# A change to a kernel

A Trainium2 kernel in raw Bass. Each change is traced through the code before it is run; then its result is given, and at the end why.

## The inputs

From the reference program:

~~~python
D_MODEL = 1024
BATCH = 1
SEQ = 256
DEPTH = 2
DEC_BATCH = 1
DEC_SEQ = 64
PAST_LEN = 256
CHUNK = 64
Q_BLOCK = 128
EPS = 1e-6
NEG_INF = -1e30
H_A = 4
DK_A = 32
DV_A = 64
GLA_RANK = 16
GLA_TAU = 16.0
H_D = 4
DK_D = 64
DV_D = 128
H_R = 4
DK_R = 64
DV_R = 64
ROPE_BASE = 10000.0
D_FF = 2816
W_GLA = H_A * DV_A
W_DIFF = H_D * DV_D
W_RET = H_R * DV_R
D_MIX = W_GLA + W_DIFF + W_RET
IN_SPLITS = (GLA_RANK, H_A * DK_A, H_A * DK_A, W_GLA, W_GLA,
             2 * H_D * DK_D, 2 * H_D * DK_D, W_DIFF,
             H_R * DK_R, H_R * DK_R, W_RET, W_RET)
D_IN = 3344
kernel_name = 'hymba_gla_diff_retention_macaron_step'
_drawn_inputs = setup_inputs
def setup_inputs(seed: int = 0) -> dict:
    key = jax.random.key(seed)
    ks = jax.random.split(key, 24)
    f32 = jnp.float32
    def nrm(k, shape, scale):
        return jax.random.normal(k, shape, f32) * scale
    def gain(k, shape):
        return 1.0 + 0.05 * jax.random.normal(k, shape, f32)
    return {
        'x_prompt': nrm(ks[0], (BATCH, SEQ, D_MODEL), 1.0),
        'x_sample': nrm(ks[1], (DEC_BATCH, DEC_SEQ, D_MODEL), 1.0),
        'cache_diff_k': nrm(ks[2], (DEPTH, DEC_BATCH, PAST_LEN, H_D, 2 * DK_D), 1.0),
        'cache_diff_v': nrm(ks[3], (DEPTH, DEC_BATCH, PAST_LEN, H_D, DV_D), 1.0),
        'state_gla': nrm(ks[4], (DEPTH, DEC_BATCH, H_A, DK_A, DV_A), 1.0),
        'state_ret': nrm(ks[5], (DEPTH, DEC_BATCH, H_R, DK_R, DV_R), 1.0),
        'ffn1_norm_pre': gain(ks[6], (DEPTH, D_MODEL)),
        'ffn1_w_up': nrm(ks[7], (DEPTH, D_MODEL, 2 * D_FF), D_MODEL ** -0.5),
        'ffn1_w_down': nrm(ks[8], (DEPTH, D_FF, D_MODEL), D_FF ** -0.5),
        'ffn1_norm_post': gain(ks[9], (DEPTH, D_MODEL)),
        'mix_norm_pre': gain(ks[10], (DEPTH, D_MODEL)),
        'w_in': nrm(ks[11], (DEPTH, D_MODEL, D_IN), D_MODEL ** -0.5),
        'w_gla_a2': nrm(ks[12], (DEPTH, GLA_RANK, H_A * DK_A), GLA_RANK ** -0.5),
        'b_gla_a': nrm(ks[13], (DEPTH, H_A * DK_A), 0.1),
        'gla_norm': gain(ks[14], (DEPTH, H_A, DV_A)),
        'diff_lambda': nrm(ks[15], (DEPTH, 4, DK_D), 0.1),
        'diff_subln': gain(ks[16], (DEPTH, DV_D)),
        'ret_norm': gain(ks[17], (DEPTH, H_R, DV_R)),
        'w_out': nrm(ks[18], (DEPTH, D_MIX, D_MODEL), D_MIX ** -0.5),
        'mix_norm_post': gain(ks[19], (DEPTH, D_MODEL)),
        'ffn2_norm_pre': gain(ks[20], (DEPTH, D_MODEL)),
        'ffn2_w_up': nrm(ks[21], (DEPTH, D_MODEL, 2 * D_FF), D_MODEL ** -0.5),
        'ffn2_w_down': nrm(ks[22], (DEPTH, D_FF, D_MODEL), D_FF ** -0.5),
        'ffn2_norm_post': gain(ks[23], (DEPTH, D_MODEL)),
    }
def setup_inputs(seed=0):
    import zlib
    import numpy as np
    out = dict(_drawn_inputs(seed))
    spreads = {}
    factors = {'diff_lambda': 3.473}
    for name, (base, spread) in spreads.items():
        noise = np.random.default_rng([zlib.crc32(name.encode()), seed]).standard_normal(out[name].shape)
        drawn = base * np.exp(spread * noise) if base else spread * noise
        out[name] = jnp.asarray(drawn.astype(out[name].dtype))
    for name, factor in factors.items():
        out[name] = (out[name] * factor).astype(out[name].dtype)
    return out
~~~

## The kernel

This version passes the check below. Parts that the changes do not touch are left out, as marked.

~~~python
from contextlib import ExitStack
import numpy as np
import concourse.bass as bass
from concourse import mybir
F32 = mybir.dt.float32
F32R = mybir.dt.float32r
U8 = mybir.dt.uint8
ACT = mybir.ActivationFunctionType
ALU = mybir.AluOpType
AX = mybir.AxisListType
P = 128
DEPTH, D, D_FF, D_IN = 2, 1024, 2816, 3344
T_P, T_S, PAST = 256, 64, 256
T = T_P + T_S
KD = D // P
KF = D_FF // P
TOK = (0, 128, 192)
EPS = 1e-6
RANK, H, DK_A, DV_A, DK_D, DV_D, DK_R, DV_R = 16, 4, 32, 64, 64, 128, 64, 64
# ... lines 20 to 23 left out
ROWS = ROW_B + 12
# ... lines 25 to 33 left out
G_F1, G_MIX = 0, KF + KD
G_OUT = G_MIX + N_MIX
G_F2 = G_OUT + N_OUT
# ... lines 37 to 43 stand in the diff
STAT_OF = {"b": 4, "c": 5}
STAT_BANK = {"b": 4, "c": 6}
LEVELS = (128, 64, 32, 16, 8, 4, 2, 1, 0)
SPLITS = DKK + DV + (GV, GV + 1, RV, RV + 1)
ATT = [(h, b) for h in range(H) for b in range(3)]
KEYS = (1, 2, 3)
# ... lines 50 to 52 left out
G_BANK = tuple(v if v < OPENING + 2 else (v - OPENING - 2) % 3 for v in range(N_MIX))
G_PRIOR = tuple(max([w for w in range(v) if G_BANK[w] == G_BANK[v]], default=None) for v in range(N_MIX))
def tile_steps(v, *cuts):
    at = (0,) + cuts + (KD,)
# ... lines 57 to 59 left out
    tile_steps(4, 6)[:1] + [("logit",)] + tile_steps(4, 6)[1:] + P8[5][:1] + [("decay",)] + P8[5][1:] + tile_steps(6) + [("past", 0), ("past", 1), ("rot", 0), ("weight", 0)]
# ... lines 61 to 93 left out
        elif kind in ("tok", "ret_kt"):
# ... lines 95 to 119 left out
        elif kind in ("gla_state", "ret_state"):
            pe.append(kind)
            dve.append(kind)
        elif kind in ("gla_o", "rot", "ret_s", "ret_o"):
# ... lines 124 to 162 left out
def constants():
    parts, at = [], {}
    def add(name, a):
        at[name] = (sum(x.shape[1] for x in parts), a.shape[1])
# ... lines 167 to 203 left out
    mean, pick = np.zeros((P, 8, 44)), np.zeros((P, 8, P))
    for q, (c, w) in ROW_AT.items():
        for h in range(w):
            rows = slice(h * P // w, (h + 1) * P // w)
# ... lines 208 to 221 left out
def build(nc, ins, outs, table_at):
    ctx = ExitStack()
    with ctx:
        def sb(name, shape, dt=F32):
            return ctx.enter_context(nc.sbuf_tensor(name, shape, dt))
        def sem(name):
            return ctx.enter_context(nc.semaphore(name))
# ... lines 229 to 236 left out
        N_PAR = 16 * 10
        NCONST -= 8 * P
        const = sb("const", [P, NCONST])
# ... lines 240 to 246 stand in the diff
        rs = sb("rs", [P, T])
        var = sb("var", [P, 4])
        inv = sb("inv", [P, 4])
        ssum = sb("ssum", [P, T])
# ... lines 251 to 254 left out
        def placer(start):
            here = [start]
            def place(name, shape, dt=F32):
                size = (1 if dt == U8 else 4) * int(np.prod(shape[1:]))
                t = nc.alloc_sbuf_tensor_at(name, shape, dt, offset=here[0])
                here[0] += (size + 31) // 32 * 32
                return t
            return place, here
        place, here = placer(base)
# ... lines 264 to 266 left out
        place, here = placer(region)
# ... lines 268 to 272 left out
        place, here = placer(region)
        x_in = place("x_in", [P, 3, D])
        par_in = place("par_in", [P, P])
        lam_in = place("lam_in", [P, DEPTH, 4, DK_D])
        lam_p = place("lam_p", [P, DEPTH * 2, DK_D])
        place, here = placer(region)
        z0 = here[0]
# ... lines 280 to 287 stand in the diff
        dv_tok = place("dv_tok", [P, 3, H, P])
        gv_tok = place("gv_tok", [P, 3, 256])
        gk_tok = place("gk_tok", [P, 3, P])
        scores = place("scores", [P, H, 4, P])
# ... lines 292 to 294 left out
        kc_t = place("kc_t", [P, H, PAST])
        vc = place("vc", [P, 2, H * P])
        decay = place("decay", [P, T])
        wgt_0 = place("wgt_0", [P, T])
        qk_0 = place("qk_0", [P, 2, T])
# ... lines 300 to 307 stand in the diff
        st_r = place("st_r", [P, 2, 2, DV_R])
# ... lines 309 to 316 stand in the diff
        ps_g, ps_m = ps[:, 0:4, :], ps[:, 4:8, :]
        ps_stat, ps_rs = ps[:, 6, :], ps[:, 7, :]
# ... lines 319 to 323 left out
        def C(name):
            a, n = table_at[name]
            return const[:, a:a + n]
        x_loaded = sem("x_loaded")
# ... lines 328 to 333 stand in the diff
        w_hi, w_lo, w_used = sem("w_hi"), sem("w_lo"), sem("w_used")
        evac = sem("evac")
        x_new = sem("x_new")
        y_norm = sem("y_norm")
        xn_hi, xn_lo = sem("xn_hi"), sem("xn_lo")
        sq_x = sem("sq_x")
        x_sum_hi, x_sum = sem("sum_of_last_squares"), sem("sum_of_squares_of_x")
        x_stat, x_root = sem("mean_square_of_x_replicated"), sem("root_of_mean_square_of_x")
        x_add = sem("x_add")
        ss_mm = sem("ss_mm")
        ss_sqrt = sem("ss_sqrt")
        inv_out = sem("inv_out")
        rs_mm = sem("rs_mm")
        up_mul, silu, prod = sem("gate_scaled"), sem("silu_done"), sem("hidden_product")
        hid_hi, hid_lo = sem("hid_hi"), sem("hid_lo")
        y_sq = sem("y_sq")
        y_acc = sem("y_acc")
        past_in = sem("past_in")
        kv_stored, st_stored = sem("keys_and_values_stored"), sem("states_stored")
        params = sem("params")
        y_stored = sem("y_stored")
        passed = sem("passed")
        x_turn, x_turned, y_turn = sem("x_turned_on_pe"), sem("x_turned_and_copied"), sem("y_turned_on_pe")
        y_rows, y_scaled, y_last = sem("y_rows"), sem("y_rows_scaled"), sem("y_last_rows")
        x_mm = sem("x_mm")
        mem_set = sem("scores_zeroed")
        lam_s = sem("lam_s")
        mix = {k: sem(f"mix_{k}") for k in ("pe", "act", "dve", "pool")}
        place_of = {k: {name: n + 1 for n, name in enumerate(v)} for k, v in MILESTONES.items()}
        reached = {"pe": 0, "act": 0, "dve": 0, "pool": 0}
        def mark(who, instruction, name):
            reached[who] = reached[who] % len(MILESTONES[who]) + 1
            assert place_of[who][name] == reached[who], (who, name, MILESTONES[who][reached[who] - 1])
            instruction.then_inc(mix[who], 1)
# ... lines 368 to 374 left out
        def _(sp):
            def load(l, u, s, src, k):
                sp.wait_ge(w_used, l * UNITS + u + 1)
                sp.dma_start(raw[s][:, 0:k * P].rearrange("p (k c) -> p k c", k=k), src).then_inc(raw_in[s], 16)
# ... lines 379 to 420 left out
        def hi(act, l, u, i=0):
            if u >= UNITS:
                l, u = l + 1, u - UNITS
            if l < DEPTH:
                s, cols = slot(l, u), blocks_of(u) * P
                act.wait_ge(raw_in[s], 16 * i + landed(l, u))
                act.activation(w_h[s][:, 0:cols], raw[s][:, 0:cols], ACT.Copy).then_inc(w_hi, 1)
# ... lines 428 to 435 left out
        def _(pool):
# ... lines 437 to 457 left out
            def qk(l, n):
                cols = slice(0, T_P if LEVELS[n] >= 64 else T)
                after(pool, l, "act", f"weight{n}")
                if n >= 2:
                    after(pool, l, "pe", f"level{n - 2}")
# ... lines 463 to 468 stand in the diff
                sum_x(l, 0)
                if l == 0:
                    for i in range(PIECES):
# ... lines 472 to 477 stand in the diff
                pool.wait_ge(w_used, SLOTS + l * UNITS + U_MIX)
                then_pass(pool)
                pool.dma_start(kc_raw, ins["cache_diff_k"][bass.ds(l, 1), 0].rearrange("a (i p) h d -> p (a i) (h d)", p=P)
# ... lines 481 to 492 stand in the diff
                    if kind == "decay":
                        dist(l, 0)
# ... lines 495 to 505 left out
                    elif kind == "gla_state":
                        after(pool, l, "dve", "gla_state")
                        then_pass(pool)
                        for i, name in enumerate(("prompt", "sample")):
                            pool.dma_start(outs[f"state_gla_{name}"][bass.ds(l, 1), 0].rearrange("a h d v -> (a h d) v"),
                                           st_a[:, i, :]).then_inc(st_stored, 16)
# ... lines 512 to 521 left out
                    elif kind == "ret_state":
                        after(pool, l, "dve", "ret_state")
                        then_pass(pool)
                        for i, name in enumerate(("prompt", "sample")):
                            pool.dma_start(outs[f"state_ret_{name}"][bass.ds(l, 1), 0].rearrange("a (j h) d v -> (a h d) j v", j=2),
                                           st_r[:, i, :, :]).then_inc(st_stored, 16)
# ... lines 528 to 538 left out
        def _(pe):
# ... lines 540 to 570 left out
            def stat_y(l, m):
                pe.wait_ge(y_acc, (l * 3 + m + 1) * (KD - 1) + 2)
                for i in range(3):
                    pe.matmul(ps_stat[:, i:i + 1], ssum[:, TOK[i]:TOK[i] + P], C("ones")[:, 0:1], start=i == 0, stop=False,
                              skip_group_check=True)
                pe.wait_ge(y_sq, (l * 3 + m + 1) * KD)
                for i in range(3):
                    mm = pe.matmul(ps_stat[:, i:i + 1], sq[1][:, TOK[i]:TOK[i] + P], C("ones")[:, 0:1], start=False, stop=True,
                                   skip_group_check=True)
# ... lines 580 to 589 left out
            def ffn(l, u0, g0, norm, n, m):
# ... lines 591 to 615 left out
                if last:
                    pe.wait_ge(evac, l * GROUPS + g0 + KF)
# ... lines 618 to 620 left out
                if last:
                    pe.wait_ge(evac, l * GROUPS + g0 + KF + KD - 1)
                    pe.wait_ge(x_turned, 6)
                    turned(y, Y_BANK, 0, KD - 1, y_turn)
                    pe.wait_ge(evac, l * GROUPS + g0 + KF + KD)
# ... lines 626 to 647 left out
            half_rows = lambda h: slice(64 * (h % 2), 64 * (h % 2) + 64)
            def heads_out(bank, j, sc, v_tok, s0, q0):
                pair = (2 * j, 2 * j + 1)
                out = lambda h: ps[half_rows(h), bank, :]
                v = lambda h, i: v_tok[:, i, h * 64:(h + 1) * 64]
                s = lambda h: sc[:, h, :, :].rearrange("p b c -> p (b c)")
                for h in pair:
                    pe.matmul(out(h)[:, 0:256], v(h, 0), s(h)[:, 256:512], start=True, stop=False, skip_group_check=True)
                for h in pair:
# ... lines 657 to 665 stand in the diff
                    who, name = READER[SHARED[i - 1][0]]
                    after(pe, l, who, f"{name}{SHARED[i - 1][1]}")
                else:
                    pe.wait_ge(evac, l * GROUPS + G_MIX + OPENING)
# ... lines 670 to 676 stand in the diff
                    mark("pe", mm, f"kct{n}")
                elif kind == "logit":
# ... lines 679 to 690 stand in the diff
                        after(pe, l, "pool", f"qk{n}")
                    if n:
                        after(pe, l, "dve", f"score{n - 1}")
# ... lines 694 to 702 left out
                    for tile, at, b in todo:
                        for h in range(H):
# ... lines 705 to 707 left out
                            else:
                                s0 = TOK[tile] + 64 * b
# ... lines 710 to 713 left out
                elif kind == "ketok":
                    after(pe, l, "dve", "k_end")
                    shared_free(l, kind)
                    for i in range(3):
                        mm = pe.transpose(bank3[:, i * P:(i + 1) * P], qk_w[0][:, 1, TOK[i]:TOK[i] + P], C("ident"))
                    mark("pe", mm, "ketok")
                elif kind == "gla_state":
                    after(pe, l, "act", "ketok")
# ... lines 722 to 733 stand in the diff
                        shared_free(l, kind, n)
                    else:
                        after(pe, l, "act", "abs")
                        after(pe, l, "dve", "minus")
                    mark("pe", pe.matmul(ps[:, ROT_BANK[n], 0:T], C("rot"), z[:, RQ + n, :], start=True, stop=True), f"rot{n}")
                elif kind == "ret_s":
# ... lines 740 to 743 left out
                    for at, w, si, ti, st in ((256, 256, 0, 0, True), (0, 128, P, P, False), (128, 128, TOK[2], TOK[2], False)):
                        for hh, bank in ((0, 3), (1, 7)):
                            r = half_rows(hh)
                            mm = pe.matmul(ps[:, bank, at:at + w], k[r, si:si + P], q[r, ti:ti + w], start=st, stop=at == 128,
                                           skip_group_check=True)
# ... lines 749 to 755 left out
                elif kind == "ret_state":
                    after(pe, l, "act", "ret_kt1")
                    after(pe, l, "act", "tok11")
                    shared_free(l, kind)
                    for j in range(2):
                        c = slice(j * P, (j + 1) * P)
# ... lines 762 to 775 stand in the diff
                    mark("pe", pe.matmul(bank3[:, 0:T], C("mean64"), y[:, 6 + n, :], start=True, stop=True), f"ret_mu{n}")
                elif kind == "att_s":
                    h, b = ATT[n]
# ... lines 779 to 795 stand in the diff
                    after(pe, l, *(("act", f"att_t{n - 1}") if n else ("dve", "gla_o1")))
                    for kt in range(KEYS[ATT[n][1]]):
                        p = probs[:, n % 2, kt * P:(kt + 1) * P]
# ... lines 799 to 814 left out
                elif kind == "stat":
# ... lines 816 to 822 left out
                    if n == "a":
                        rows = list(ROW_AT)
# ... lines 825 to 827 left out
                    else:
                        for i in range(3):
                            mm = pe.matmul(ps[:, STAT_BANK[n], T + i:T + i + 1], z[:, STAT_OF[n], TOK[i]:TOK[i] + P], C("head128"), start=True, stop=True,
                                           skip_group_check=True)
                    mark("pe", mm, f"ms_{n}")
                elif kind == "spread":
                    j = HEAD_ORDER.index(n)
                    after(pe, l, "dve", {4: "inv_b", 5: "inv_c"}.get(n, "inv_a"))
# ... lines 836 to 842 stand in the diff
                                           start=True, stop=True)
                    mark("pe", mm, f"spread{n}")
                elif kind == "out":
                    if n == 0:
                        pe.wait_ge(evac, l * GROUPS + G_MIX + N_MIX)
                        after(pe, l, "act", "tok7")
                    opening_step(l, U_OUT, 2, n, HEAD_ORDER, xw_h, xw_l)
            for l in range(DEPTH):
# ... lines 851 to 854 left out
                for kind, *arg in SCHEDULE:
                    if kind == "part":
                        v, k0, k1 = arg
                        if k0 == 0:
                            pe.wait_ge(w_lo, l * UNITS + U_MIX + v + 1)
                            if G_PRIOR[v] is not None:
                                pe.wait_ge(evac, l * GROUPS + G_MIX + G_PRIOR[v] + 1)
# ... lines 862 to 864 left out
                for v in range(OPENING, N_OUT):
                    pe.wait_ge(w_lo, l * UNITS + U_OUT + v + 1)
                    if v >= 6:
                        pe.wait_ge(evac, l * GROUPS + G_OUT + v - 5)
# ... lines 869 to 874 left out
        def _(act):
            act.dma_start(const[:, 0:FIRST], ins["tables"][:, 0:FIRST]).then_inc(x_loaded, 16)
            norms = ("ffn1_norm_pre", "ffn1_norm_post", "mix_norm_pre", "mix_norm_post", "ffn2_norm_pre", "ffn2_norm_post")
            for n, name in enumerate(norms):
                r = n * DEPTH * KD
                act.dma_start(par_in[r:r + DEPTH * KD, :], ins[name].rearrange("l (k p) -> (l k) p", p=P)).then_inc(par_loaded, 16)
            act.dma_start(par_in[ROW_B:ROW_B + DEPTH, :], ins["b_gla_a"]).then_inc(par_loaded, 16)
            act.dma_start(par_in[ROW_GLA:ROW_GLA + 2 * DEPTH, :], ins["gla_norm"].rearrange("l (j h) v -> (l j) (h v)", j=2)
                          ).then_inc(par_loaded, 16)
# ... lines 884 to 890 stand in the diff
            def tile(t, k):
                return t[:, k, :] if isinstance(k, int) else t[:, bass.ds(k, 1), :].rearrange("p a t -> p (a t)")
            def split_hi(l, n, k, src, gain):
                scale = 1.0 if gain is None else gains[l][:, gain, k:k + 1]
                dst = xw_h if gain is None else xn_h
                act.activation(dst[:, k, :], src[:, k, :], ACT.Copy, scale=scale).then_inc(xn_hi, 1)
            def root_x(l, m):
                act.wait_ge(x_stat, l * 3 + m + 1)
                act.activation(sq[0][:, :], ps_stat[:, 0:T], ACT.Sqrt, scale=1.0 / D).then_inc(x_root, 1)
            def root_y(l, m, half):
                act.wait_ge(ss_mm, l * 3 + m + 1)
                act.activation(var[:, 0:3], ps_stat[:, 0:3], ACT.Sqrt, scale=(4.0 if half else 1.0) / D).then_inc(ss_sqrt, 1)
# ... lines 903 to 917 left out
            def y_tile(l, m, i, phase, bank, b, gain, used):
                act.wait_ge(w_used, used)
                act.wait_ge(y_acc, l * 3 * (KD - 1) + (m + (phase * (KD - 1) + 1)))
                act.activation(sq[b][:, :], ps[:, bank, 0:T], ACT.Square).then_inc(y_sq, 1)
                scale = gains[l][:, gain, m:m + 1] if i is None else gains[l][:, gain, bass.ds(m, 1)]
                act.activation(tile(y, m), ps[:, bank, 0:T], ACT.Copy, scale=scale).then_inc(evac, 1)
            def ffn(l, u0, norm, n):
# ... lines 925 to 927 left out
                def up_step(i, q, ahead, late):
# ... lines 929 to 932 left out
                    act.activation(gate[q][:, :], gate[q][:, :], ACT.Silu).then_inc(silu, 1)
# ... lines 934 to 936 left out
                    act.activation(tile(hid_h, v), up[q][:, :], ACT.Copy).then_inc(hid_hi, 1)
# ... lines 938 to 960 left out
                if last:
                    for hf in range(2):
                        act.wait_ge(x_turn, hf + 1)
                        for i in range(3):
                            r, c = half(i, hf)
                            act.activation(x_out[:, r, c], ps[:, X_BANK[2 * i + hf], :], ACT.Copy).then_inc(x_turned, 1)
# ... lines 967 to 974 left out
            def mixer_step(l, kind, n):
                bank3 = ps[:, 3, :]
                rows3 = bank3[:, 0:3 * P].rearrange("p (i c) -> p i c", i=3)
# ... lines 978 to 986 left out
                elif kind == "logit":
                    after(act, l, "pe", "logit")
                    mark("act", act.activation(wgt[0][:, :], ps[:, 7, 0:T], ACT.Abs, bias=smalls[l][:, C_BIAS:C_BIAS + 1]), "abs")
                    act.drain()
                    act.activation(wgt[0][:, :], wgt[0][:, :], ACT.Exp, scale=-1.0)
                    act.drain()
# ... lines 993 to 1008 left out
                elif kind == "gla_keys":
                    mark("act", act.activation(q_s[:, :], decay[:, T_P:T], ACT.Exp, scale=1.0 / 16), "from_start")
                    for i, t in enumerate((T_P - 1, T - 1)):
                        act.activation(tiny[:, i:i + 1], decay[:, t:t + 1], ACT.Copy, scale=1.0 / 16)
                        act.activation(tiny[:, 2 + i:3 + i], decay[:, t:t + 1], ACT.Exp, scale=1.0 / 16)
                    act.drain()
                    after(act, l, "pool", "qk6")
                    act.activation(wgt[0][:, 0:T_P], decay[:, 0:T_P], ACT.Exp, scale=-1.0 / 16, bias=tiny[:, 0:1])
# ... lines 1017 to 1026 stand in the diff
                    after(act, l, "dve", f"att_max{n}")
                    for m in range(2 if b < 2 else 1):
                        p = probs[:, s, m * keys:(m + 1) * keys]
                        i = act.activation(p, p, ACT.Exp, bias=tiny[:, 8 + 2 * s + m:9 + 2 * s + m],
                                           accum_out=tiny[:, 12 + 2 * s + m:13 + 2 * s + m])
                    mark("act", i, f"att_e{n}")
                elif kind == "att_t":
                    keys = KEYS[ATT[n][1]]
# ... lines 1035 to 1044 left out
                elif kind == "squares":
                    act.drain()
# ... lines 1047 to 1054 left out
                elif kind == "root":
                    dst, src = (root_a, bank3[0:44, 0:T]) if n == "a" else (var_h[:, STAT_OF[n] - 4, :], ps[:, STAT_BANK[n], T:T + 3])
                    after(act, l, "pe", f"ms_{n}")
# ... lines 1058 to 1064 stand in the diff
                elif kind == "ahead":
                    for v in (4, 5):
                        hi(act, l, U_OUT + v)
# ... lines 1068 to 1098 left out
            for hf in range(2):
                r, c = half(2, hf)
                act.wait_ge(y_turn, hf + 1)
                act.activation(x_in[:, r, c], ps[:, Y_BANK[4 + hf], :], ACT.Copy, scale=inv[:, 2:3]).then_inc(y_scaled, 1)
# ... lines 1103 to 1108 left out
        def _(dve):
            dve.sem_inc(y_acc, 2)
            for k in range(KD):
                if k == 2:
                    dve.wait_ge(par_mm, 1)
                    rows = ps_m[:, 2, 0:ROWS]
# ... lines 1115 to 1256 left out
            def rows_out(l, m):
# ... lines 1258 to 1261 left out
                for hf in range(2):
                    dve.wait_ge(y_turn, hf + 1)
                    for i in range(2):
                        r, c = half(i, hf)
                        dve.scalar_tensor_tensor(x_out[:, r, c], ps[:, Y_BANK[2 * i + hf], :], inv[:, i:i + 1], x_out[:, r, c],
                                                 ALU.mult, ALU.add).then_inc(y_rows, 1)
            def mixer_step(l, kind, n):
                bank3 = ps[:, 3, :]
# ... lines 1270 to 1273 left out
                elif kind == "decay":
                    dve.drain()
                    after(dve, l, "act", "softplus")
                    dve.tensor_tensor(qk_w[0][:, 1, :], qk_w[0][:, 0, :], wgt[0][:, :], ALU.subtract)
                    dve.drain()
# ... lines 1279 to 1283 left out
                elif kind == "level":
# ... lines 1285 to 1289 left out
                    elif n == 1:
                        dve.drain()
# ... lines 1292 to 1295 left out
                    else:
                        dve.drain()
# ... lines 1298 to 1308 left out
                elif kind == "gla_keys":
                    after(dve, l, "act", "from_start")
                    mark("dve", dve.tensor_tensor(q_s[:, :], q_s[:, :], z[:, GQ, T_P:T], ALU.mult), "q_start")
                    after(dve, l, "act", "to_end")
                    after(dve, l, "pe", "level6")
# ... lines 1314 to 1324 stand in the diff
                    after(dve, l, "pe", f"gla_o{n}")
                    mark("dve", dve.tensor_copy(y[:, n, :], ps[:, 5 + n, 0:T]), f"gla_o{n}")
                elif kind == "att_s":
                    h, b = ATT[n]
                    keys, s = KEYS[b] * P, n % 2
# ... lines 1330 to 1338 left out
                    dve.drain()
                    mark("dve", dve.tensor_reduce(tiny[:, 8 + 2 * s:8 + 2 * s + maps], pr, axis=AX.X, op=ALU.max, negate=True),
                         f"att_max{n}")
                elif kind == "att_a":
                    b, s = ATT[n][1], n % 2
                    keys = KEYS[b] * P
# ... lines 1345 to 1349 left out
                    dve.drain()
                    if b < 2:
                        p1 = probs[:, s, keys:2 * keys]
                        dve.tensor_scalar(p1, p1, inv_p[:, 1:2], smalls[l][:, C_LAM:C_LAM + 1], ALU.mult, ALU.mult)
                        dve.drain()
# ... lines 1355 to 1358 left out
                elif kind == "rot":
                    zt, t = z[:, RQ + n, :], y[:, 7, :]
                    after(dve, l, "pe", f"rot{n}")
                    dve.drain()
                    dve.tensor_tensor(t, ps[:, ROT_BANK[n], 0:T], C("sin"), ALU.mult)
                    dve.tensor_tensor(zt, zt, C("cos"), ALU.mult)
                    dve.drain()
                    mark("dve", dve.tensor_tensor(zt, zt, t, ALU.add), f"rot{n}")
                elif kind == "ret_dec":
                    dve.drain()
# ... lines 1369 to 1379 left out
                elif kind == "ret_state":
                    after(dve, l, "pe", "ret_state")
                    for j in range(2):
                        for hh in range(2):
                            r = slice(64 * hh, 64 * hh + 64)
# ... lines 1385 to 1391 stand in the diff
                    after(dve, l, "pe", f"ret_o{n}")
                    mark("dve", dve.tensor_copy(y[:, 6 + n, :], bank3[:, 0:T]), f"ret_o{n}")
                elif kind == "ret_mu":
                    dve.drain()
                    after(dve, l, "pe", f"ret_mu{n}")
                    mark("dve", dve.tensor_tensor(y[:, 6 + n, :], y[:, 6 + n, :], bank3[:, 0:T], ALU.subtract), f"ret_xc{n}")
                elif kind == "root":
# ... lines 1399 to 1404 stand in the diff
                        i = dve.tensor_tensor(inv_2[32:44, :], inv_a[32:44, :], inv_2[32:44, :], ALU.subtract)
                    else:
                        i = dve.reciprocal(inv_h[:, STAT_OF[n] - 4, :], var_h[:, STAT_OF[n] - 4, :])
                    mark("dve", i, f"inv_{n}")
                elif kind == "spread":
# ... lines 1410 to 1413 left out
                    i = dve.scalar_tensor_tensor(y[:, n, :], y[:, n, :], smalls[l][:, gains_at[n]:gains_at[n] + 1],
                                                 ps[:, 4 + HEAD_ORDER.index(n) % 2, 0:T], ALU.mult, ALU.mult)
# ... lines 1416 to 1422 stand in the diff
                elif kind == "ahead":
                    for v in (4, 5):
                        lo(dve, l, U_OUT + v)
            for l in range(DEPTH):
# ... lines 1427 to 1433 left out
                def z_tile(v):
                    src = ps[:, G_BANK[v], 0:T]
# ... lines 1436 to 1446 stand in the diff
                    lambda_final()
                for v in (6, 7):
# ... lines 1449 to 1466 left out
                dve.wait_ge(evac, l * GROUPS + G_OUT + N_OUT)
# ... lines 1468 to 1482 left out
def kernel(**inputs):
# ... lines 1484 to 1489 left out
    arrays, ins, outs = {}, {}, {}
    for name in _INS + ["tables", "masks"]:
        a = _np.ascontiguousarray(tables if name == "tables" else masks if name == "masks" else inputs[name])
        arrays[f"in_{name}_dram"] = a
        ins[name] = nc.dram_tensor(f"in_{name}_dram", a.shape, _mybir.dt.from_np(a.dtype), kind="ExternalInput").ap()
    for name, shape in _OUTS.items():
        outs[name] = nc.dram_tensor(f"out_{name}_dram", shape, F32, kind="ExternalOutput").ap()
# ... lines 1497 to 1499 left out
~~~

## The check

Each version is built for the chip and then run in the instruction-level simulator with its race detector on. The run must end, and the outputs must be finite and agree with the reference within bounds. A version can fail by a data race, a semaphore race, a deadlock, NaN or inf, wrong values, a read of memory that it has not written, or a refusal by the build. The simulator fills memory that was never written with NaN and refuses most reads of bytes that still belong to an earlier tile.

## Change 1, to the kernel above

~~~diff
--- before.py
+++ after.py
@@ -37,7 +37,8 @@
 GROUPS = G_F2 + KF + KD
 GQ, GK, GV, RQ, RK, RV, GR, RG = 0, 1, 2, 4, 6, 8, 22, 24
 DQ, DKK, DV = (10, 13, 16, 19), (11, 14, 17, 20), (12, 15, 18, 21)
-NZ = 26
+NZ = 22
+PLACE = [sum(j not in DQ for j in range(i)) for i in range(26)]
 W_IN_TILE = (0, 1, 2, 3, 18, 19, 20, 21, 22, 23, 6, 10, 14, 7, 11, 15, 8, 12, 16, 9, 13, 17, 4, 5, 24, 25)
 ROW_AT = {0: (0, 2), 1: (2, 2), 6: (4, 2), 7: (6, 2), 2: (8, 1), 3: (9, 1)}
 HEAD_ORDER = (2, 3, 4, 5, 0, 1, 6, 7)
@@ -240,7 +241,7 @@
         pick = sb("pick", [P, 8, P], F32R)
         mask = sb("mask", [P, (6 + 2) * 96], U8)
         par = sb("par", [P, DEPTH, PARAMS])
-        a2 = sb("a2", [RANK, DEPTH, P])
+        a2 = sb("a2", [P, DEPTH, P])
         lam_e = sb("lam_e", [P, DEPTH * 2])
         gains = [par[:, l, 0:6 * KD].rearrange("p (a k) -> p a k", a=6) for l in range(DEPTH)]
         smalls = [par[:, l, 6 * KD:PARAMS] for l in range(DEPTH)]
@@ -280,8 +281,8 @@
         z = place("z", [P, NZ, T])
         xw_h = nc.alloc_sbuf_tensor_at("xw_h", [P, KD, T], F32R, offset=z0)
         xw_l = nc.alloc_sbuf_tensor_at("xw_l", [P, KD, T], F32R, offset=z0 + 4 * KD * T)
-        scores_r = nc.alloc_sbuf_tensor_at("scores_r", [P, H, 4, P], F32, offset=z0 + 4 * DQ[3] * T)
-        assert 4 * P * H <= (NZ - DQ[3]) * T and 2 * KD <= DQ[2]
+        scores_r = nc.alloc_sbuf_tensor_at("scores_r", [P, H, 4, P], F32, offset=z0 + 4 * PLACE[DV[2]] * T)
+        assert 4 * P * H <= (NZ - PLACE[DV[2]]) * T and 2 * KD <= PLACE[DKK[3]]
         rv_tok = place("rv_tok", [P, 3, 256])
         rk_tok = place("rk_tok", [P, 3, 256])
         dk_tok = place("dk_tok", [P, 3, H, P])
@@ -300,8 +301,10 @@
         alr = ssum_x
         wgt = [wgt_0, ssum]
         qk_w = [qk_0, sq_2[:, :].rearrange("p (a t) -> p a t", a=2)]
-        s0_a = place("s0_a", [P, DV_A])
-        s0_r = place("s0_r", [P, 2, DV_R])
+        s0_a = place("s0_a", [P, 2, P])
+        s0_r = place("s0_r", [P, 2, P])
+        qz0 = here[0]
+        qz = place("qz", [P, 2, 2, T])
         q_s = place("q_s", [P, T_S])
         q_r = place("q_r", [P, 2, T_S])
         st_a = place("st_a", [P, 2, DV_A])
@@ -309,8 +312,8 @@
         tiny = place("tiny", [P, 32])
         var_h = place("var_h", [P, 2, 3])
         inv_h = place("inv_h", [P, 2, 3])
-        root_a, inv_a = z[0:44, DQ[2], :], z[0:44, DKK[2], :]
-        inv_2 = nc.alloc_sbuf_tensor_at("inv_2", [P, T], F32R, offset=z0 + 4 * DV[2] * T)
+        root_a, inv_a = qz[0:44, 0, 0, :], qz[0:44, 0, 1, :]
+        inv_2 = nc.alloc_sbuf_tensor_at("inv_2", [P, T], F32R, offset=qz0)
         assert here[0] <= nc.sbuf_usable_end, (here[0], nc.sbuf_usable_end)
         kc_raw = scores[:, :, :, :].rearrange("p h b c -> p (h b c)")[:, 0:2 * H * P].rearrange("p (i c) -> p i c", i=2)
         ps = ctx.enter_context(nc.psum_tensor("ps", [P, 8, 512], F32))
@@ -328,6 +331,7 @@
         par_loaded, lam_loaded = sem("parameters_loaded"), sem("lambda_and_a2_loaded")
         tables_loaded = sem("tables_loaded")
         pick_loaded = sem("pick_loaded")
+        zeroed = sem("a2_and_pick_zeroed")
         masks_loaded = sem("masks_loaded")
         par_mm = sem("par_mm")
         raw_in = [sem(f"raw_in{s}") for s in range(SLOTS)]
@@ -463,6 +467,8 @@
                 w = wgt[n % 2][:, cols].rearrange("p (o t) -> p o t", o=1)
                 mark("pool", pool.tensor_tensor(qk_w[n % 2][:, :, cols], z[:, GQ:GQ + 2, cols], w.broadcast_to([P, 2, w.shape[2]]),
                                                 ALU.mult), f"qk{n}")
+            pool.memset(a2[:, :, :], 0.0).then_inc(zeroed, 1)
+            pool.memset(pick[:, :, :].bitcast(F32), 0.0).then_inc(zeroed, 1)
             for v in range(2):
                 lo(pool, 0, v)
             for l in range(DEPTH):
@@ -472,6 +478,7 @@
                         pool.wait_ge(w_used, SLOTS + 8 + 5 * i)
                         a, b = FIRST + i * (NCONST - FIRST) // PIECES, FIRST + (i + 1) * (NCONST - FIRST) // PIECES
                         pool.dma_start(const[:, a:b], ins["tables"][:, a:b]).then_inc(tables_loaded, 16)
+                    pool.wait_ge(zeroed, 2)
                     pool.dma_start(pick[0:44, :, :].rearrange("p a b -> p (a b)"), ins["tables"][0:44, NCONST:]).then_inc(pick_loaded, 16)
                     pool.wait_ge(w_used, SLOTS + 8 + 5 * PIECES)
                     pool.dma_start(mask[:, :], ins["masks"]).then_inc(masks_loaded, 16)
@@ -481,12 +488,22 @@
                                ).then_inc(past_in, 16)
                 pool.dma_start(vc[:, :, :], ins["cache_diff_v"][bass.ds(l, 1), 0].rearrange("a (i p) h d -> p (a i) (h d)", p=P)
                                ).then_inc(past_in, 16)
-                pool.dma_start(s0_a[:, :], ins["state_gla"][bass.ds(l, 1), 0].rearrange("a h d v -> (a h d) v")
-                               ).then_inc(past_in, 16)
-                pool.dma_start(s0_r[:, :, :], ins["state_ret"][bass.ds(l, 1), 0].rearrange("a (j h) d v -> (a h d) j v", j=2)
-                               ).then_inc(past_in, 16)
                 add_y(l, 0)
                 sum_x(l, 1)
+                pool.memset(s0_a[:, :, :], 0.0)
+                pool.memset(s0_r[:, :, :], 0.0).then_inc(zeroed, 1)
+                pool.wait_ge(zeroed, 3 + l)
+                for h in range(H):
+                    pool.dma_start(s0_a[32 * h:32 * h + 32, h // 2, 64 * (h % 2):64 * (h % 2) + 64], ins["state_gla"][l, 0, h]
+                                   ).then_inc(past_in, 16)
+                for hh in range(2):
+                    pool.dma_start(s0_r[64 * hh:64 * hh + 64, :, 64 * hh:64 * hh + 64],
+                                   ins["state_ret"][l, 0].rearrange("(j h) d v -> h d j v", j=2)[hh]).then_inc(past_in, 16)
+                for b in range(2):
+                    pool.memset(qz[64:128, b, 0, :], 0.0)
+                    pool.memset(qz[0:64, b, 1, :], 0.0)
+                pool.memset(gk_tok[0:64, 2, :], 0.0)
+                pool.memset(rk_tok[0:64, 2, :], 0.0)
                 pool.memset(near[:, :, :], 0.0)
                 for kind, *arg in SCHEDULE:
                     n = arg[0] if arg else None
@@ -657,9 +674,7 @@
                     pe.matmul(out(h)[:, 128:256], v(h, 1), s(h)[:, 0:128], start=False, stop=False, skip_group_check=True)
                 for h in pair:
                     pe.matmul(out(h)[:, 256:320], v(h, 2), s(h)[:, 192:256], start=False, stop=False, skip_group_check=True)
-                for h in pair:
-                    mm = pe.matmul(out(h)[:, 256:320], s0(h), q0(h), start=False, stop=True, skip_group_check=True)
-                return mm
+                return pe.matmul(ps[:, bank, 256:320], s0[:, j, :], q0, start=False, stop=True, skip_group_check=True)
             def shared_free(l, kind, n=""):
                 i = SHARED.index((kind, n))
                 if i:
@@ -670,7 +685,7 @@
             def mixer_step(l, kind, n):
                 bank3 = ps[:, 3, :]
                 if kind == "past":
-                    pe.wait_ge(past_in, (l + 1) * 64)
+                    pe.wait_ge(past_in, l * 128 + 32)
                     pe.wait_ge(evac, l * GROUPS + G_MIX + OPENING + n + 1)
                     for h in range(H):
                         mm = pe.transpose(ps_m[:, n, h * P:(h + 1) * P], kc_raw[:, n, h * P:(h + 1) * P], C("ident"))
@@ -679,12 +694,12 @@
                     pe.wait_ge(evac, l * GROUPS + G_MIX + 1)
                     if l == 0:
                         pe.wait_ge(lam_loaded, 32)
-                    mark("pe", pe.matmul(ps[:, 7, 0:T], a2[:, l, :], alr[0:RANK, :], start=True, stop=True), "logit")
+                    mark("pe", pe.matmul(ps[:, 7, 0:T], a2[:, l, :], alr[:, :], start=True, stop=True), "logit")
                 elif kind == "tok":
                     pe.wait_ge(evac, l * GROUPS + G_MIX + SPLITS[n] + 2)
                     shared_free(l, kind, n)
                     for i in range(3):
-                        mm = pe.transpose(bank3[:, i * P:(i + 1) * P], z[:, SPLITS[n], TOK[i]:TOK[i] + P], C("ident"))
+                        mm = pe.transpose(bank3[:, i * P:(i + 1) * P], z[:, PLACE[SPLITS[n]], TOK[i]:TOK[i] + P], C("ident"))
                     mark("pe", mm, f"tok{n}")
                 elif kind == "level":
                     if n < 8:
@@ -722,12 +737,12 @@
                     after(pe, l, "dve", "score8")
                     for i in range(2):
                         pe.matmul(ps[:, 4, 0:256], gk_tok[:, i, :], gv_tok[:, i, :], start=i == 0, stop=i == 1)
-                    mark("pe", pe.matmul(ps[:, 4, 256:512], gk_tok[64:128, 2, :], gv_tok[64:128, 2, :], start=True, stop=True,
+                    mark("pe", pe.matmul(ps[:, 4, 256:512], gk_tok[:, 2, :], gv_tok[:, 2, :], start=True, stop=True,
                                          skip_group_check=True), "gla_state")
                 elif kind == "gla_o":
                     after(pe, l, "act", "placed")
-                    rows = lambda h: slice(h * 32, h * 32 + 32)
-                    mark("pe", heads_out(5 + n, n, scores, gv_tok, lambda h: s0_a[rows(h), :], lambda h: q_s[rows(h), :]), f"gla_o{n}")
+                    pe.wait_ge(past_in, (l + 1) * 128)
+                    mark("pe", heads_out(5 + n, n, scores, gv_tok, s0_a, q_s[:, :]), f"gla_o{n}")
                 elif kind == "rot":
                     pe.wait_ge(evac, l * GROUPS + G_MIX + RQ + n + 2)
                     if n >= 2:
@@ -762,14 +777,13 @@
                         for i in range(2):
                             pe.matmul(bank3[:, 2 * j * P:(2 * j + 1) * P], rk_tok[:, i, c], rv_tok[:, i, c], start=i == 0, stop=i == 1,
                                       skip_group_check=True)
-                        mm = pe.matmul(bank3[:, (2 * j + 1) * P:(2 * j + 2) * P], rk_tok[64:128, 2, c], rv_tok[64:128, 2, c],
+                        mm = pe.matmul(bank3[:, (2 * j + 1) * P:(2 * j + 2) * P], rk_tok[:, 2, c], rv_tok[:, 2, c],
                                        start=True, stop=True, skip_group_check=True)
                     mark("pe", mm, "ret_state")
                 elif kind == "ret_o":
                     after(pe, l, "dve", f"ret_s{n}")
                     shared_free(l, kind, n)
-                    mark("pe", heads_out(3, n, scores_r, rv_tok, lambda h: s0_r[half_rows(h), h // 2, :],
-                                         lambda h: q_r[half_rows(h), h // 2, :]), f"ret_o{n}")
+                    mark("pe", heads_out(3, n, scores_r, rv_tok, s0_r, q_r[:, n, :]), f"ret_o{n}")
                 elif kind == "ret_mu":
                     after(pe, l, "dve", f"ret_o{n}")
                     shared_free(l, kind, n)
@@ -779,17 +793,14 @@
                     keys = KEYS[b] * P
                     pe.wait_ge(evac, l * GROUPS + G_MIX + DKK[h] + 2)
                     after(pe, l, "dve", f"att_max{n - 1}" if n else "gla_o1")
+                    k = z[:, PLACE[DKK[h]], :]
                     if b < 2:
                         for m in range(2):
-                            r = half_rows(m)
-                            mm = pe.matmul(ps[:, 4 + m, 0:keys], z[r, DQ[h], TOK[b]:TOK[b] + P], z[r, DKK[h], 0:keys], start=True, stop=True)
+                            mm = pe.matmul(ps[:, 4 + m, 0:keys], qz[:, h % 2, m, TOK[b]:TOK[b] + P], k[:, 0:keys], start=True, stop=True)
                     else:
-                        for at, w in ((0, PAST), (PAST, P)):
-                            for m in range(2):
-                                r = half_rows(m)
-                                kk = z[r, DKK[h], TOK[2]:T] if at else kc_t[r, h, :]
-                                mm = pe.matmul(ps[r, 4, at:at + w], z[r, DQ[h], T_P:T], kk, start=True, stop=True,
-                                               skip_group_check=True)
+                        both = qz[:, h % 2, :, T_P:T]
+                        pe.matmul(ps[:, 4, 0:PAST], both, kc_t[:, h, :], start=True, stop=True, skip_group_check=True)
+                        mm = pe.matmul(ps[:, 4, PAST:keys], both, k[:, TOK[2]:T], start=True, stop=True, skip_group_check=True)
                     mark("pe", mm, f"att_s{n}")
                 elif kind == "att_t":
                     after(pe, l, "dve", f"att_a{n}")
@@ -836,7 +847,7 @@
                     after(pe, l, "dve", f"head{HEAD_ORDER[j - 2]}" if j >= 2 else "att_max11")
                     bank = 4 + j % 2
                     if n in ROW_AT:
-                        mm = pe.matmul(ps[:, bank, 0:T], pick[0:44, n, :], inv_2[0:44, :], start=True, stop=True)
+                        mm = pe.matmul(ps[:, bank, 0:T], pick[:, n, :], inv_2[:, :], start=True, stop=True)
                     else:
                         for i in range(3):
                             mm = pe.matmul(ps[:, bank, TOK[i]:TOK[i] + P], inv_h[:, n - 4, i:i + 1].broadcast_to([P, P]), C("ident"),
@@ -884,7 +895,8 @@
             act.dma_start(par_in[ROW_ATT:ROW_ATT + DEPTH, :], ins["diff_subln"]).then_inc(par_loaded, 16)
             act.dma_start(par_in[ROW_RET:ROW_RET + 2 * DEPTH, :], ins["ret_norm"].rearrange("l (j h) v -> (l j) (h v)", j=2)
                           ).then_inc(par_loaded, 16)
-            act.dma_start(a2[:, :, :], ins["w_gla_a2"].rearrange("l r c -> r l c")).then_inc(lam_loaded, 16)
+            act.wait_ge(zeroed, 1)
+            act.dma_start(a2[0:RANK, :, :], ins["w_gla_a2"].rearrange("l r c -> r l c")).then_inc(lam_loaded, 16)
             act.dma_start(lam_in[:, :, :, :].rearrange("p l a b -> p (l a b)"),
                           ins["diff_lambda"].rearrange("(o l) a b -> o (l a b)", o=1).broadcast_to([P, DEPTH * 4 * DK_D])
                           ).then_inc(lam_loaded, 16)
@@ -1017,10 +1029,12 @@
                     mark("act", act.activation(wgt[0][:, T_P:T], decay[:, T_P:T], ACT.Exp, scale=-1.0 / 16, bias=tiny[:, 1:2]), "to_end")
                 elif kind == "ketok":
                     after(act, l, "pe", "ketok")
-                    mark("act", act.activation(gk_tok[:, :, :], rows3, ACT.Copy), "ketok")
+                    act.activation(gk_tok[:, 0:2, :], rows3[:, 0:2, :], ACT.Copy)
+                    mark("act", act.activation(gk_tok[64:128, 2, :], rows3[64:128, 2, :], ACT.Copy), "ketok")
                 elif kind == "ret_kt":
                     after(act, l, "pe", f"ret_kt{n}")
-                    mark("act", act.activation(rk_tok[:, :, n * P:(n + 1) * P], rows3, ACT.Copy), f"ret_kt{n}")
+                    act.activation(rk_tok[:, 0:2, n * P:(n + 1) * P], rows3[:, 0:2, :], ACT.Copy)
+                    mark("act", act.activation(rk_tok[64:128, 2, n * P:(n + 1) * P], rows3[64:128, 2, :], ACT.Copy), f"ret_kt{n}")
                 elif kind == "att_s":
                     b, s = ATT[n][1], n % 2
                     keys = KEYS[b] * P
@@ -1058,7 +1072,7 @@
                     mark("act", act.activation(dst, src, ACT.Sqrt, bias=C("eps")[0:44 if n == "a" else P, :]), f"sqrt_{n}")
                 elif kind == "gates":
                     act.wait_ge(evac, l * GROUPS + G_MIX + N_MIX)
-                    mark("act", act.activation(z[:, GR:GR + 4, :], z[:, GR:GR + 4, :], ACT.Silu), "gates")
+                    mark("act", act.activation(z[:, PLACE[GR]:PLACE[GR] + 4, :], z[:, PLACE[GR]:PLACE[GR] + 4, :], ACT.Silu), "gates")
                 elif kind == "spread":
                     after(act, l, "dve", f"head{n}")
                     split_hi(l, 2, n, y, None)
@@ -1314,11 +1328,11 @@
                     mark("dve", dve.tensor_tensor(qk_w[0][:, 1, :], z[:, GK, :], wgt[0][:, :], ALU.mult), "k_end")
                 elif kind == "gla_state":
                     after(dve, l, "pe", "gla_state")
-                    dve.wait_ge(past_in, (l + 1) * 64)
+                    dve.wait_ge(past_in, (l + 1) * 128)
                     for h in range(H):
                         r, c = slice(32 * h, 32 * h + 32), slice(64 * h, 64 * h + 64)
                         dve.tensor_copy(st_a[r, 0, :], ps[r, 4, c])
-                        i = dve.scalar_tensor_tensor(st_a[r, 1, :], s0_a[r, :], tiny[r, 3:4], ps[r, 4, 256 + 64 * h:320 + 64 * h],
+                        i = dve.scalar_tensor_tensor(st_a[r, 1, :], s0_a[r, h // 2, 64 * (h % 2):64 * (h % 2) + 64], tiny[r, 3:4], ps[r, 4, 256 + 64 * h:320 + 64 * h],
                                                      ALU.mult, ALU.add)
                     mark("dve", i, "gla_state")
                 elif kind == "gla_o":
@@ -1385,7 +1399,7 @@
                             g = float((1.0 - 2.0 ** (-5.0 - (2 * j + hh))) ** T_S)
                             at = 2 * j * P + 64 * hh
                             dve.tensor_copy(st_r[r, 0, j, :], bank3[r, at:at + 64])
-                            i = dve.scalar_tensor_tensor(st_r[r, 1, j, :], s0_r[r, j, :], g, bank3[r, at + P:at + P + 64],
+                            i = dve.scalar_tensor_tensor(st_r[r, 1, j, :], s0_r[r, j, 64 * hh:64 * hh + 64], g, bank3[r, at + P:at + P + 64],
                                                          ALU.mult, ALU.add)
                     mark("dve", i, "ret_state")
                 elif kind == "ret_o":
@@ -1399,6 +1413,8 @@
                     after(dve, l, "act", f"sqrt_{n}")
                     if n == "a":
                         dve.reciprocal(inv_a, root_a)
+                        dve.drain()
+                        dve.memset(inv_2[:, :].bitcast(F32), 0.0)
                         dve.drain()
                         dve.tensor_copy(inv_2[0:44, :], inv_a)
                         dve.drain()
@@ -1416,7 +1432,7 @@
                     if n in (0, 1, 6, 7):
                         dve.drain()
                         after(dve, l, "act", "gates")
-                        i = dve.tensor_tensor(y[:, n, :], y[:, n, :], z[:, GR + n if n < 2 else RG + n - 6, :], ALU.mult)
+                        i = dve.tensor_tensor(y[:, n, :], y[:, n, :], z[:, PLACE[GR + n if n < 2 else RG + n - 6], :], ALU.mult)
                     mark("dve", i, f"head{n}")
                 elif kind == "lo":
                     split_lo(l, 2, n, y, None, HEAD_ORDER.index(n))
@@ -1436,11 +1452,16 @@
                     scale = DK_A ** -0.5 if v - 1 == GQ else 0.125 if v - 1 in DQ + (RK, RK + 1) else None
                     dve.wait_ge(w_used, SLOTS + l * UNITS + U_MIX + v + 1)
                     if v == 0:
-                        dve.tensor_tensor(alr[0:RANK, :], src[0:RANK, :], rs[0:RANK, :], ALU.mult).then_inc(evac, 1)
+                        dve.tensor_tensor(alr[:, :], src, rs[:, :], ALU.mult).then_inc(evac, 1)
+                    elif v - 1 in DQ:
+                        b = DQ.index(v - 1) % 2
+                        dve.scalar_tensor_tensor(qz[0:64, b, 0, :], src[0:64, :], scale, rs[0:64, :], ALU.mult, ALU.mult)
+                        dve.scalar_tensor_tensor(qz[64:128, b, 1, :], src[64:128, :], scale, rs[64:128, :], ALU.mult, ALU.mult
+                                                 ).then_inc(evac, 1)
                     elif scale is None:
-                        dve.tensor_tensor(z[:, v - 1, :], src, rs[:, :], ALU.mult).then_inc(evac, 1)
+                        dve.tensor_tensor(z[:, PLACE[v - 1], :], src, rs[:, :], ALU.mult).then_inc(evac, 1)
                     else:
-                        dve.scalar_tensor_tensor(z[:, v - 1, :], src, scale, rs[:, :], ALU.mult, ALU.mult).then_inc(evac, 1)
+                        dve.scalar_tensor_tensor(z[:, PLACE[v - 1], :], src, scale, rs[:, :], ALU.mult, ALU.mult).then_inc(evac, 1)
                 for v in range(OPENING):
                     z_tile(v)
                 if l == 0:
~~~

### Trace

Step 1. Hunks in order.
- `NZ` 26→22, `PLACE` added; `z` is indexed through it.
- `a2` grows from 16 to 128 partitions.
- `scores_r` moves to `PLACE[DV[2]]`.
- `s0_a`, `s0_r` become [P,2,P]; `qz` [P,2,2,T] is added.
- `root_a`, `inv_a`, `inv_2` move into `qz`.
- Semaphore `zeroed` is new.
- Pool clears `a2` and `pick`; the pick load waits for 2.
- Pool: state loads move behind `add_y`/`sum_x`, become six DMAs, with memsets of `s0_*`, `qz` halves, `gk_tok`, `rk_tok`.
- `heads_out`: the per-head state matmuls become one of K=128.
- PE: `past` waits for `l * 128 + 32`; tok reads `z` through `PLACE`; logit, gla_state, gla_o, ret_state, ret_o, att_s and spread use full partitions.
- ACT: waits on `zeroed`; ketok and ret_kt copies are split; gates use `PLACE`.
- DVE: the `past_in` total becomes 128 per layer; state slices, `inv_2` memset, gates and `z_tile` change.

Step 2. `PLACE`. Indices 0..10 map to themselves; 11→10, 12→11, 14→12, 15→13, 17→14, 18→15, 20→16, 21→17, 22..25→18..21. The highest slot is 21 and `NZ` is 22. `z[:, PLACE[GR]:PLACE[GR] + 4]` is 18..21, the four gates. GQ to RV+1 are at most 9, so unchanged uses of them stay correct.

Step 3. `scores_r`: 4*128*4 = 2048 floats against (22-15)*320 = 2240, and 2*8 = 16 <= `PLACE[20]` = 16. Both asserts hold. The buffer used to start on the slot of DQ[3] (v = 20) and now starts on that of DV[2] (v = 19). Does `ret_o1` precede the evacuation of v = 19? Lines 61 to 93, with the rest of the schedule, are left out, so this cannot be decided.

Step 4. `a2`, `alr`. The memset covers all of `a2`, `zeroed` reaches 1, and ACT waits for 1 before loading rows 0:16. Rows 16..127 of `a2` are zero, so finite `alr` rows contribute nothing. `alr` is now written in full from `src`. Whether the matmul of v = 0 writes 128 rows stands in left-out lines; the bank would otherwise hold whatever was there before.

Step 5. `zeroed` counts. Pool gives 1 and 2 at the start, 3 in layer 0 and 4 in layer 1; `pool.wait_ge(zeroed, 3 + l)` wants 3 and 4. All increments come from Pool instructions in sequence, so the counts are unambiguous. The unmarked `s0_a` memset precedes the marked one, and each core keeps its own partitions in both, so completion of the second covers the first.

Step 6. State layout. Head h lands at rows 32h, block h//2, columns 64*(h%2). For pair j, heads 2j and 2j+1 fill columns 0:64 and 64:128, and other rows are zero. One matmul writes [128,64] at 256:320, matching the two halves of `out(h)`. For `s0_r` the source `"(j h) d v -> h d j v"[hh]` is [64,2,64] and the destination is [64,2,64]. In `ret_o`, `q_r[:, n, :]` gives heads 2n and 2n+1. DVE slices use the same offsets. Values agree.

Step 7. `qz`. Map m is zero outside rows 64m..64m+63, so K=128 yields the old 64-row product. For b = 2, `both` is [128, 2, 64], giving 128 output rows with m = 0 above m = 1, as `ps[r, 4, ...]` did. The double buffer is h%2: DQ[2] (v = 17) overwrites h = 0. `z_tile(17)` waits on PE's use of v = 17, so att_s2 must precede that group in PE order. The schedule is again left out, so this stays open.

Step 8. `inv_2` shares `qz[:, 0, 0]` with `root_a`. `reciprocal(inv_a, root_a)`, drain, memset, drain, copy: `root_a` is dead by the memset, and `inv_a` lies in `qz[.., 0, 1]`. Zeros in rows 44..127 meet zeroed `pick` rows. The dirtied halves are cleared again in layer 1 by the per-layer memsets.

Step 9. `gk_tok[0:64, 2]` and `rk_tok[0:64, 2]` are cleared on Pool each layer, and the split ACT copies leave them alone. PE waits on Pool's `qk{n}` marks at the levels, and gla_state follows `score8`, so the zeros are in place for gla. Operands start at partitions 0, 32, 64 or 96 throughout, legal.

Step 10. `past_in` in layer 0. Increments: `kc_raw` 16, `vc` 16, four of `s0_a` 64, two of `s0_r` 32, total 128. The waits for `(l + 1) * 128` in gla_o and gla_state match the total.

Step 11. The new partial wait: `pe.wait_ge(past_in, l * 128 + 32)`, then transposes of `kc_raw`. Does 32 mean that kc and vc have landed? Pool issues kc, then vc, then runs `add_y(l, 0)` and `sum_x(l, 1)`, waits only on `zeroed`, and issues six more DMAs on the same semaphore. No printed line between makes Pool wait for `past_in` to reach 32. `add_y` and `sum_x` take time, but nothing printed ties them to these loads.

Step 12. Can other increments fill it? With the `vc` load landed (16) and the first `s0_a` load landed (16), the value is 32 while `kc_raw` is still arriving. The Trainium skill's DMA page states that two DMAs through one queue are not ordered in completion, that partial increments of several DMAs in flight can pass a threshold early, and that each in-flight transfer wants its own semaphore. Issue order on the Pool queue therefore does not close this. The old wait, `(l + 1) * 64`, was the full total of four loads and could not be met otherwise.

Step 13. Could PE's wait always come before the state loads are issued? PE's `past` needs evacuated mixer tiles, which need x after `add_y(l, 0)`. Pool issues the state loads right after `sum_x(l, 1)`, with no dependence on `past`. Both streams run together, so different increments can meet the wait. Layer 1 repeats it with 160: base 128, fully reached in layer 0 by the gla_o wait, then the same mixture of eight loads.

Step 14. Weighing. The layout arithmetic and zeroing hold. The orders of `scores_r` against v = 19 and of `qz` against v = 17 hang on unseen lines. The ambiguous threshold of 32 stands on printed lines and is met at the first `past` of layer 0, ahead of the attention. The forecast is a semaphore race on `past_in`; a data race over reused storage is the second possibility.

Verdict before the run: it fails with a semaphore race (chance of passing: 24 in 100).

### Result

The version was refused by the build.

~~~text
AssertionError: matmul: the stationary operand (lhsT) lowers to [[1280, 128], [320, 2], [1, 64]], which must be a [K, M] pattern with exactly one free dimension (got 3 dims including the partition dim); slice or rearrange lhsT so its free dims merge (the compiler back end: "RHS AP can only have one free dimension")
  line 1518, in kernel: build(nc, ins, outs, table_at)
  line 555, in build: @block.tensor
  line 875, in _: mixer_step(l, kind, arg[0] if arg else None)
  line 802, in mixer_step: pe.matmul(ps[:, 4, 0:PAST], both, kc_t[:, h, :], start=True, stop=True, skip_group_check=True)
~~~

## Trying a fix

The build refuses the stationary operand at `pe.matmul(ps[:, 4, 0:PAST], both, kc_t[:, h, :], ...)`. `qz` is [P, 2, 2, T], and T is 320, so a partition holds 2 * 2 * 320 = 1280 elements. `both = qz[:, h % 2, :, T_P:T]` leaves 2 maps at step 320 and 64 tokens at step 1. They could merge only if the map step were 64, so two free dimensions remain where one is allowed. Step 7 counted 128 output rows but not the dimensions. The change set this off by fusing the two maps; the next line passes `both` too. A repair needs a stationary slice per map, with output on that map's half of the rows. All 128 input partitions stay in use because the zero halves of `qz` select the map. Splitting the matmul leaves the `qz` layout and its writers alone.

~~~diff
--- before.py
+++ after.py
@@ -799,7 +799,8 @@
                             mm = pe.matmul(ps[:, 4 + m, 0:keys], qz[:, h % 2, m, TOK[b]:TOK[b] + P], k[:, 0:keys], start=True, stop=True)
                     else:
-                        both = qz[:, h % 2, :, T_P:T]
-                        pe.matmul(ps[:, 4, 0:PAST], both, kc_t[:, h, :], start=True, stop=True, skip_group_check=True)
-                        mm = pe.matmul(ps[:, 4, PAST:keys], both, k[:, TOK[2]:T], start=True, stop=True, skip_group_check=True)
+                        for at, kk in ((0, kc_t[:, h, :]), (PAST, k[:, TOK[2]:T])):
+                            for m in range(2):
+                                mm = pe.matmul(ps[half_rows(m), 4, at:at + kk.shape[1]], qz[:, h % 2, m, T_P:T], kk,
+                                               start=True, stop=True, skip_group_check=True)
                     mark("pe", mm, f"att_s{n}")
                 elif kind == "att_t":
~~~

Each stationary slice is now [128, 64] with one free dimension, and the four outputs cover the same two row halves and 384 columns as before the change. The last matmul still carries the mark. The patch adds no count and no space. The refusal hid whatever the run itself would show: the threshold of 32 on `past_in` from steps 11 and 12 remains and likely races, and the reuse of `scores_r` and `qz` rests on left-out lines. Chance of passing: 27 in 100.

The patched version failed with a data race.

~~~text
RaceCondition: Serialization hazard (Pool instruction with Q7 core 0 writing SBUF partitions 64-79 then Pool instruction with Q7 core 4 writing SBUF partitions 64-79): the earlier instruction is Pool instruction #45 and engine Pool is only synchronized with Pool instructions through #36 when the current instruction issues; two Q7 cores both reading, or both writing, the same 16 SBUF partitions at the same time can corrupt data and hang the Pool engine (seen on trn2 hardware). Make the Pool engine wait for the earlier instruction's completion before it issues the current one.
Earlier instruction:
I-805 :  PL Memset out=[dt.float32@qz_89_set+82560:[[1280, 64], [1, 320]]] mode=Const constant=0 
Current instruction:
I-809 :  PL Memset out=[dt.float32@probs_80_set:[[1024, 128], [1, 768]]] mode=Const constant=0 
~~~

### A second try, on top of the first

The first fault is gone, since the build now finishes; an older one of change 1 shows. Offset 82560 is 64 * 1280 + 640, so #45 is the memset of `qz[64:128, b, 0, :]` for b = 1. Cores are counted from the start partition, so core 0 writes partitions 64-79 there. The memset of `near` starts at partition 0 and gives them to core 4. Between them stand three memsets and no wait. The b = 0 clear has the same slip. Clearing all partitions would meet the DVE's halves, so the last of these clears, of `rk_tok`, should signal and Pool should wait; it uses the same low cores, after the others. `zeroed` then gains two per layer. The untouched fault of steps 11 and 12 is mended too: Pool waits for both cache loads before the state loads.

~~~diff
--- before.py
+++ after.py
@@ -493,5 +493,6 @@
                 pool.memset(s0_a[:, :, :], 0.0)
                 pool.memset(s0_r[:, :, :], 0.0).then_inc(zeroed, 1)
-                pool.wait_ge(zeroed, 3 + l)
+                pool.wait_ge(zeroed, 3 + 2 * l)
+                pool.wait_ge(past_in, l * 128 + 32)
                 for h in range(H):
                     pool.dma_start(s0_a[32 * h:32 * h + 32, h // 2, 64 * (h % 2):64 * (h % 2) + 64], ins["state_gla"][l, 0, h]
@@ -504,5 +505,6 @@
                     pool.memset(qz[0:64, b, 1, :], 0.0)
                 pool.memset(gk_tok[0:64, 2, :], 0.0)
-                pool.memset(rk_tok[0:64, 2, :], 0.0)
+                pool.memset(rk_tok[0:64, 2, :], 0.0).then_inc(zeroed, 1)
+                pool.wait_ge(zeroed, 4 + 2 * l)
                 pool.memset(near[:, :, :], 0.0)
                 for kind, *arg in SCHEDULE:
~~~

Pool's `zeroed` waits become 3 and 4 in layer 0, 5 and 6 in layer 1, each equal to the total raised so far. The clears end before `near` is written. State-load increments now follow the 32 that PE's `past` counts, and that wait needs only loads already issued, so no cycle arises. Open risks are `scores_r` against v = 19, the reuse of `qz`, and the rows behind `alr`, all resting on left-out lines. Chance of passing: 62 in 100.

The patched version passed the check.

The pass confirms both tries together: the split matmuls satisfy the build and the Pool order satisfies the check; the version was not run on a chip. The patch cures the faults but uses four matmuls where the change wanted two, and holds the state loads back until both cache loads have landed; a semaphore of their own would avoid that. No run tested the `past_in` wait alone. "A repair needs a stationary slice per map" is false: adjoining sample columns would do. "would meet the DVE's halves" guessed at left-out order.

## Why change 1 failed

The rule that decides the refusal comes from the build's message: lhsT is a [K, M] pattern with one free dimension. The original kernel kept it by passing `z[r, DQ[h], T_P:T]`, one run of 64 columns for each map.

The second fault has another rule. In a Pool compute instruction the Q7 cores are counted from the start partition of the operand, so a memset that starts at partition 64 and one that starts at partition 0 give the same 16 partitions to different cores. The Trainium skill's page "GPSIMD Engine Reference" says that consecutive Pool instructions are not a barrier between the cores. Before the change, this stretch of Pool code printed no clear that starts at partition 64.

On a chip. The build refuses this version, so no program exists and nothing reaches a chip.

The trace in hindsight. Step 7 held the deciding operand and accepted it: "`both` is [128, 2, 64], giving 128 output rows". It took two free dimensions for 128 stationary columns without writing out their steps. Step 9 then closed legality with "Operands start at partitions 0, 32, 64 or 96 throughout, legal", which tests start partitions and not the free pattern. Nor did it ask which core serves a memset that starts at 64, which decided the second fault. Step 5 had asked about cores, but only for the `s0_a` and `s0_r` clears.

Step 14 ranked only run-time faults, although a refusal by the build comes before any of them.

The threshold of steps 11 to 13 was never tested without its mend. Their argument stands: `vc` and one state load also make 32 while `kc_raw` is in flight, and the state loads' increments were ordered neither after the wait nor after the increments it counts. In the patched version Pool waits for `l * 128 + 32` before it issues the state loads, so they come after the counted ones.

To carry over. When a change joins several stationary operands into one matmul, write out the [step, count] list of lhsT and check that its free dimensions merge into one; a product of counts equal to 128 is not enough. When it adds Pool instructions that start at different partitions, work out which core serves each group of 16. Where two cores both read or both write one group, or one reads what the other wrote, make Pool wait for the earlier instruction's completion, unless a wait or an explicit drain already covers it.
